# A change to a kernel

A Trainium2 kernel in Tile. Each change is traced through the code before it is run; then its result is given, and at the end why.

## The inputs

From the reference program:

~~~python
D_MODEL = 1024
BATCH = 1
SEQ = 1024
DEPTH = 2
DEC_BATCH = 1
DEC_SEQ = 256
PAST_LEN = 128
HEAD_DIM = 64
GRID_W = 64
ROPE_THETA = 10000.0
EPS = 1e-6
A_HEADS = D_MODEL // (2 * HEAD_DIM)
A_PATTERNS = ((128, 1), (512, 4), (2048, 16))
B_Q_HEADS = D_MODEL // (2 * HEAD_DIM)
B_KV_HEADS = B_Q_HEADS // 4
Q_BLOCK = 128
C_HEADS = D_MODEL // (2 * HEAD_DIM)
C_CHUNK = 64
D_GROUPS = D_MODEL // (2 * HEAD_DIM)
D_GROUP_DIM = HEAD_DIM
D_CHUNK = 128
D_FF = 4 * D_MODEL
N_EVEN = (DEPTH + 1) // 2
N_ODD = DEPTH // 2
A_W = A_HEADS * HEAD_DIM
B_QW = B_Q_HEADS * HEAD_DIM
B_KVW = B_KV_HEADS * HEAD_DIM
AB_IN = 3 * A_W + B_QW + 2 * B_KVW
AB_OUT = A_W + B_QW
C_W = C_HEADS * HEAD_DIM
D_W = D_GROUPS * D_GROUP_DIM
CD_IN = 4 * C_W + 4 * C_HEADS + 2 * D_W
CD_OUT = C_W + D_W
kernel_name = 'hybrid_bidir_encoder_dilated_gqa_mlstm_sgu'
_drawn_inputs = setup_inputs
def setup_inputs(seed: int = 0) -> dict:
    key = jax.random.key(seed)
    ks = jax.random.split(key, 24)
    def nrm(k, shape, scale):
        return jax.random.normal(k, shape, jnp.float32) * scale
    f_bias = jnp.linspace(3.0, 6.0, C_HEADS, dtype=jnp.float32)
    gate_bias = jnp.stack([nrm(ks[8], (N_ODD, C_HEADS), 0.1),
                           f_bias + nrm(ks[9], (N_ODD, C_HEADS), 0.1),
                           nrm(ks[10], (N_ODD, C_HEADS), 0.1),
                           f_bias + nrm(ks[11], (N_ODD, C_HEADS), 0.1)], axis=1)
    return {
        'x_prompt': nrm(ks[0], (BATCH, SEQ, D_MODEL), 1.0),
        'x_sample': nrm(ks[1], (DEC_BATCH, DEC_SEQ, D_MODEL), 1.0),
        'c_prompt': nrm(ks[2], (BATCH, D_MODEL), 1.0),
        'c_sample': nrm(ks[3], (DEC_BATCH, D_MODEL), 1.0),
        'w_in_ab': nrm(ks[4], (N_EVEN, D_MODEL, AB_IN), D_MODEL ** -0.5),
        'w_out_ab': nrm(ks[5], (N_EVEN, AB_OUT, D_MODEL), AB_OUT ** -0.5),
        'qk_norm_g': 1.0 + nrm(ks[6], (N_EVEN, 2, HEAD_DIM), 0.02),
        'w_in_cd': nrm(ks[7], (N_ODD, D_MODEL, CD_IN), D_MODEL ** -0.5),
        'w_out_cd': nrm(ks[12], (N_ODD, CD_OUT, D_MODEL), CD_OUT ** -0.5),
        'gate_bias': gate_bias,
        'mh_norm_g': 1.0 + nrm(ks[13], (N_ODD, C_HEADS, HEAD_DIM), 0.02),
        'sg_norm_g': 1.0 + nrm(ks[14], (N_ODD, D_W), 0.02),
        'w_spatial': nrm(ks[15], (N_ODD, D_GROUPS, D_CHUNK, D_CHUNK), D_CHUNK ** -0.5),
        'b_spatial': nrm(ks[16], (N_ODD, D_GROUPS, D_CHUNK), 0.02),
        'w_ada': nrm(ks[17], (DEPTH, D_MODEL, 6 * D_MODEL), D_MODEL ** -0.5),
        'b_ada': nrm(ks[18], (DEPTH, 6 * D_MODEL), 0.02),
        'norm_g': 1.0 + nrm(ks[19], (DEPTH, 4, D_MODEL), 0.02),
        'w_ff1': nrm(ks[20], (DEPTH, D_MODEL, D_FF), D_MODEL ** -0.5),
        'w_ff2': nrm(ks[21], (DEPTH, D_FF, D_MODEL), D_FF ** -0.5),
    }
def setup_inputs(seed=0):
    import zlib
    import numpy as np
    out = dict(_drawn_inputs(seed))
    spreads = {}
    factors = {'qk_norm_g': 8.0, 'mh_norm_g': 8.0, 'sg_norm_g': 8.0, 'b_spatial': 7.636}
    for name, (base, spread) in spreads.items():
        noise = np.random.default_rng([zlib.crc32(name.encode()), seed]).standard_normal(out[name].shape)
        drawn = base * np.exp(spread * noise) if base else spread * noise
        out[name] = jnp.asarray(drawn.astype(out[name].dtype))
    for name, factor in factors.items():
        out[name] = (out[name] * factor).astype(out[name].dtype)
    return out
~~~

## The kernel

This version passes the check below. Parts that the changes do not touch are left out, as marked.

~~~python
import math
from contextlib import ExitStack, contextmanager
import numpy as np
import concourse.bass as bass
import concourse.tile as tile
from concourse import mybir
F32 = mybir.dt.float32
F32R = mybir.dt.float32r
BF16 = mybir.dt.bfloat16
AF = mybir.ActivationFunctionType
OP = mybir.AluOpType
AX = mybir.AxisListType
PSUM = bass.MemoryType.PSUM
DRAM = bass.MemoryType.DRAM
P = 128
D = 1024
# ... lines 17 to 20 left out
HD = 64
# ... lines 22 to 35 left out
    for _ in steps(items, stages):
        pass
class Trunk:
    def __init__(self, tc, I, O):
        self.tc, self.nc, self.I, self.O = tc, tc.nc, I, O
    def f(self, ap):
        return ap.bitcast(F32)
# ... lines 43 to 52 left out
    def pool(self, stack, name, bufs=1, side=None, space=None):
        kw = {} if space is None else dict(space=space)
        return stack.enter_context(self.tc.tile_pool(name=name, bufs=bufs, side=side, reuse_waits="tile", **kw))
    def psums(self, stack, **tags):
        p = self.pool(stack, "psum", space=PSUM)
        self.ps = lambda tag: p.tile([P, tags[tag][0]], F32, name=tag, bufs=tags[tag][1])
    @contextmanager
    def after(self, *instructions):
        with ExitStack() as s:
            for i in instructions:
                s.enter_context(self.tc.issue_after(i.ins))
            yield
    def split(self, hi, lo, src, eng=None):
# ... lines 66 to 72 left out
    def misc(self, stack, b4, bx, side=None):
        p = self.pool(stack, "misc", side=side)
        self.t4 = lambda: p.tile([P, D], F32, name="w4", bufs=b4)
        self.tx = lambda: p.tile([P, D], F32, name="x", bufs=bx)
        self.trow = lambda n: p.tile([P, D], F32, name="row" + n, bufs=1)
    def bc_row(self, l, seg, g, name):
        b = self.trow(name)
        src = self.abg[l, seg]
# ... lines 81 to 84 left out
        self.nc.scalar.activation(junk, src, AF.Square, accum_out=ss)
# ... lines 86 to 105 left out
        ps = []
# ... lines 107 to 113 left out
    def pre3(self, st, t, l, seg, natural=False):
        nc = self.nc
        sl = self.natural(t) if natural else slice(t * P, (t + 1) * P)
        hi, lo = self.hT
        shift = self.shc[:, l, 0 if seg == SH1 else 1, group(t)]
        ps = st.pop(("ps", t))
# ... lines 120 to 123 left out
    def load_x(self, st, stage, t):
        x = st["x", t] = self.tx()
        src = self.rows(self.I["x_prompt"] if t < 8 else self.I["x_sample"], t) if stage == 0 else self.xd[stage][t]
# ... lines 127 to 135 left out
    def ada_setup(self, tag):
        nc, I = self.nc, self.I
        sp = self.small
        self.ident = sp.tile([P, P], F32, name="ident")
# ... lines 140 to 144 left out
        ps = self.ps(tag)
# ... lines 146 to 163 left out
    def ada(self, pool, w, l, seg, q, tag):
# ... lines 165 to 170 left out
        ps = self.ps(tag)
# ... lines 172 to 185 left out
        nc.vector.tensor_add(col, col, self.bcol[:, l, seg, None, :].to_broadcast([P, 2, KB]))
# ... lines 187 to 189 left out
        g = self.ncol[:, l, n, None, :].to_broadcast([P, 2, KB])
        if seg in (SC1, SC2):
            nc.vector.scalar_tensor_tensor(col, col, 1.0, g, op0=OP.add, op1=OP.mult)
# ... lines 193 to 195 left out
        nc.tensor.transpose(pr[:16, :P], col.rearrange("p g b -> p (g b)"), self.ident)
# ... lines 197 to 206 left out
    def w_raw(self, src, n):
        raw = self.rawp.tile([P, 1088], F32, name="raw", bufs=4)
        v = raw[:, :2 * n].rearrange("p (k n) -> p k n", k=2)
        self.nc.sync.dma_start(v, src.rearrange("(k p) n -> p k n", p=P))
        return v
    def w_piece(self, pool, raw, n, bufs, width=512, eng=None):
        hi = pool.tile([P, 2, width], F32R, name="wh", bufs=bufs)
        lo = pool.tile([P, 2, width], F32R, name="wl", bufs=bufs)
        self.split(hi[:, :, :n], lo[:, :, :n], raw, eng)
        return [(hi[:, i, :n], lo[:, i, :n]) for i in range(2)]
    def token_mm(self, outs, sl, w):
        nc = self.nc
        hi, lo = self.hT
        for k in range(KB):
            first, last = k == 0, k == KB - 1
            for i in range(2):
                for o, c in outs:
                    nc.tensor.matmul(o, hi[:, k, sl], w[k][i][:, c], start=first and i == 0, stop=False)
            for o, c in outs:
                nc.tensor.matmul(o, lo[:, k, sl], w[k][0][:, c], start=False, stop=last)
    def chunks(self, pool, specs, bufs, raws=None, width=512):
        halves = lambda n: [slice(0, n)] if n <= 512 else [slice(0, n // 2), slice(n // 2, n)]
        raws = raws or [self.w_raw(specs[0][0][256 * i:256 * i + 256], specs[0][1]) for i in range(4)]
        ready = [self.w_piece(pool, r, specs[0][1], bufs, width, self.nc.gpsimd if i % 2 else None) for i, r in enumerate(raws)]
        for j, (src, n, before, after) in enumerate(specs):
            w = [x for p in ready for x in p]
            nxt = specs[j + 1] if j + 1 < len(specs) else None
            ready, raws = [], []
            spare = bufs - 4
            for t in range(NT):
# ... lines 237 to 240 left out
                sl = slice(t * P, (t + 1) * P)
                outs = [(self.ps("z")[:, :c.stop - c.start], c) for c in halves(n)]
                self.token_mm(outs, sl, w)
# ... lines 244 to 247 left out
                after(t, [o for o, _ in outs])
                yield
    def rope(self, z, cos, sin, nh, half, t):
# ... lines 251 to 254 left out
        nc.vector.tensor_mul(v(a[:, :n]), v(z), cos[:, t, None, :].to_broadcast([P, nh, HD]))
        m = HD // (2 * half)
        if m == 1:
            s = lambda x: x.rearrange("p (h s d) -> p h s d", s=2, d=half)
            sn = sin[:, t, None, :].to_broadcast([P, nh, HD]).rearrange("p h (s d) -> p h s d", s=2)
            nc.vector.tensor_mul(s(b[:, :n]), s(z)[:, :, ::-1, :], sn)
        else:
            q = lambda x: x.rearrange("p (h m s d) -> p h m s d", m=m, s=2, d=half)
            sn = sin[:, t, None, :].to_broadcast([P, nh, HD]).rearrange("p h (m s d) -> p h m s d", m=m, s=2)
            for j in range(m):
# ... lines 265 to 284 stand in the diff
        nc, I, tc = self.nc, self.I, self.tc
        self.zd = {n: self.dram.tile([P, NT, w], F32, name="z" + n)
                   for n, w in (("qb", 512), ("vb", P), ("qa", 512), ("ka", 512), ("va", 512))}
        with ExitStack() as s:
            self.psums(s, z=(512, 4), tr=(512, 2), M=(512, 2))
            tb = self.pool(s, "tab")
# ... lines 291 to 293 left out
            s1 = s.enter_context(ExitStack())
            self.misc(s1, 1, 2)
            t2p = self.pool(s1, "t2")
            self.t2 = lambda: t2p.tile([P, 512], F32, name="w2", bufs=3)
            self.ada_setup("M")
# ... lines 299 to 303 left out
            for i, x in enumerate(todo):
# ... lines 305 to 307 left out
                self.ada(ap, w[i], *x, "M")
# ... lines 309 to 314 left out
            raws = [self.w_raw(I["w_in_ab"][256 * i:256 * i + 256, 1536:2048], 512) for i in range(4)]
            self.load_x(st, 0, 1)
            tabs = {}
            def table(n, tag):
                tabs[n] = tb.tile([P, NT, HD], F32, name=n, tag=tag)
                nc.sync.dma_start(tabs[n], I[n])
# ... lines 321 to 323 left out
            nc.sync.dma_start(gains[:, 0:2], I["qk_norm_g"][None].to_broadcast([P, 2, HD]))
            def tables():
# ... lines 326 to 330 left out
                for i, n in enumerate("qk"):
                    for tt, g in (("cosB", i), ("sinB", 2 + i)):
                        tabs[tt + n] = tabs[tt] if i else tb.tile([P, NT, HD], F32, name=tt + n, tag=tt[:3] + "A")
                        nc.gpsimd.tensor_mul(tabs[tt + n], tabs[tt], gains[:, g, None, :].to_broadcast([P, NT, HD]))
# ... lines 335 to 341 left out
            def norm(z, nh):
                sq = self.t2()
                nc.scalar.activation(sq[:, :nh * HD], z, AF.Square)
                r = self.small.tile([P, 8], F32, name="rb", bufs=3)
                nc.vector.tensor_reduce(r[:, :nh], sq[:, :nh * HD].rearrange("p (h d) -> p h d", d=HD),
                                        axis=AX.X, op=OP.add)
                self.rstd(r[:, :nh], HD)
                return r
            def scaled(a, r, nh):
                v = a[:, :nh * HD].rearrange("p (h d) -> p h d", d=HD)
                nc.gpsimd.tensor_mul(v, v, r[:, :nh].unsqueeze(2).to_broadcast([P, nh, HD]))
# ... lines 353 to 367 left out
                if t == 0:
                    table("cosA", "cosA")
                    table("sinA", "sinA")
            kds = {}
            def kvb(t, z):
                z = z[0]
# ... lines 374 to 380 stand in the diff
                nc.scalar.activation(v[:, :P], z[:, P:2 * P], AF.Copy)
                nc.sync.dma_start(self.zd["vb"][:, t], v[:, :P])
            def va(t, z):
                v = self.t2()
                nc.scalar.activation(v, z[0], AF.Copy)
                nc.sync.dma_start(self.zd["va"][:, t], v)
            def ra(name):
                def f(t, z):
                    nc.sync.dma_start(self.zd[name][:, t], self.rope(z[0], tabs["cosA"], tabs["sinA"], 8, 32, t))
                return f
            w = I["w_in_ab"]
            specs = [(w[:, 1536:2048], 512, before_qb, qb), (w[:, 2048:2304], 256, before_kvb, kvb),
                     (w[:, 0:512], 512, None, ra("qa")), (w[:, 512:1024], 512, None, ra("ka")),
                     (w[:, 1024:1536], 512, None, va)]
            steps = self.chunks(wp, specs, 4, raws)
            for _ in range(NT):
                next(steps)
            s1.close()
            t2p = self.pool(s, "t2")
            self.t2 = lambda: t2p.tile([P, 512], F32, name="w2", bufs=5)
# ... lines 401 to 403 left out
            ada = self.ada_steps(ap, self.segs[:n], "M")
            for i, _ in enumerate(steps):
                if i >= 10:
                    next(ada, None)
            for _ in ada:
                pass
    def attention0(self):
        nc, I, tc = self.nc, self.I, self.tc
        self.oT = [self.dram.tile([P, KB, P], F32, name=f"oT{t}") for t in range(NT)]
        with ExitStack() as s:
            self.psums(s, S=(1024, 2), T=(512, 2), O=(512, 1), M=(512, 1))
# ... lines 415 to 420 left out
            for n, m in (("mask1", mask1), ("mask2", mask2), ("mask_s", masks)):
                nc.sync.dma_start(m, I[n])
# ... lines 423 to 432 left out
            def k_unit(u):
                cols = slice(u * P, (u + 1) * P)
                K = self.k_tiles(kp) if u % 2 == 0 else self.k_tiles(self.kbp)
                def load(t):
                    kt = ap.tile([P, P], F32, name="kt", bufs=3)
# ... lines 438 to 444 stand in the diff
                        for X in K:
                            b = X.rearrange("p h (b n) -> p h b n", n=P)
                            for i in range(2):
                                nc.gpsimd.tensor_copy(b[:, i, NT + h].rearrange("p (c n) -> p c n", n=32),
                                                      self.f(b[:, i, 4 * h:4 * h + 4, off:off + 32]))
                return (*K, v_tile("a", cols)), load, step
# ... lines 451 to 454 left out
            def q_split(it):
                qs = ap.tile([P, 2, 2, HD], F32R, name="qs")
                src = it["q"].rearrange("p (h d) -> p h d", d=HD)
                nc.gpsimd.tensor_copy(qs[:, :, 0], src)
                it["split"] = nc.gpsimd.tensor_sub(qs[:, :, 1], src, self.f(qs[:, :, 0]))
                it["qs"] = qs
            def q_trans(it):
                ps = self.ps("M")
                for h in range(2):
                    nc.tensor.transpose(ps[:, h * P:(h + 1) * P], self.f(it["qs"][:, h]).rearrange("p a d -> p (a d)"), self.ident)
# ... lines 465 to 467 left out
            def scores(it, h):
                br, t = it["br"], it["t"]
                K, kh = it["K"], it["kh"][h]
# ... lines 471 to 485 left out
                for i in range(2):
                    for o, p in outs:
                        nc.tensor.matmul(o, it["QS"][:, h], blk(K[i])[:, p], start=(i == 0), stop=(i == 1))
                pe = ap.tile([P, 8, P], F32, name="pe", bufs=3)
                st = ap.tile([P, 4], F32, name="st", bufs=8)
                if br == "a":
# ... lines 492 to 496 left out
                    for (o, p), mk in zip(outs, masks_):
                        m = o.shape[1]
                        nc.vector.tensor_tensor_reduce(pe[:, c:c + m], o, mk, 1.0, init, op0=OP.add, op1=OP.min,
# ... lines 500 to 502 left out
                    it["exp"] = nc.scalar.activation(pe[:, :n], pe[:, :n], AF.Exp, bias=init, scale=-1.0, accum_out=st[:, 2:3])
                else:
                    nc.vector.tensor_reduce(st[:, 0:1], S[:, :n].rearrange("p b n -> p (b n)"), axis=AX.X, op=OP.min)
                    nc.scalar.activation(pe[:, :n], S[:, :n], AF.Exp, bias=st[:, 0:1], scale=-1.0, accum_out=st[:, 2:3])
                it["pe", h], it["sum", h], it["n"] = pe, st[:, 2:3], n
            def trans(it, h):
                n = it["n"]
                pT = it["pT", h] = ap.tile([P, 8, P], F32, name="pT", bufs=4)
                for b0 in range(0, n, 4):
                    m = min(4, n - b0)
                    ps = pb(self.ps("T"))
                    for b in range(m):
                        nc.tensor.transpose(ps[:, b], it["pe", h][:, b0 + b], self.ident)
                    if h == 1 and b0 + m == n:
                        nc.vector.tensor_copy(pT[:, b0:b0 + m], ps[:, :m])
                    else:
                        nc.scalar.activation(pT[:, b0:b0 + m], ps[:, :m], AF.Copy)
                if h == 1:
                    rc = ap.tile([P, 2], F32, name="rc", bufs=4)
                    for i in range(2):
                        nc.vector.reciprocal(rc[:, i:i + 1], it["sum", i])
                    rb = it["rb"] = ap.tile([P, 2, HD], F32, name="rb2", bufs=2)
                    nc.gpsimd.tensor_copy(rb, rc.unsqueeze(2).to_broadcast([P, 2, HD]))
# ... lines 526 to 535 left out
                r = self.ps("M")
# ... lines 537 to 561 left out
            ada = self.ada_steps(self.pool(sa, "ada1", side="right"), self.segs[30:], "M")
            for i in range(N + 2):
                if i < first[1]:
                    if i % 4 == 3:
                        next(ada, None)
                elif i == first[1]:
                    for _ in ada:
                        pass
# ... lines 570 to 579 left out
                if it:
                    u = it["unit"]
                    it["K"] = Ks[u]
# ... lines 583 to 592 left out
                    if u > 0 and i % 4 == 3:
                        with self.after(items[i]["split"], items[i - 1]["exp"]):
                            next(self.w_out, None)
# ... lines 596 to 608 left out
    def w_out_steps(self, src, order):
# ... lines 610 to 612 left out
        def load():
            if len(raws) < len(todo):
                _, i, c = todo[len(raws)]
                raws.append(self.w_raw(src[256 * i:256 * i + 256, c * 512:c * 512 + 512], 512))
        for _ in range(4):
# ... lines 618 to 624 left out
    def mix_out(self, l):
        nc = self.nc
        with ExitStack() as s:
# ... lines 628 to 635 left out
            def split(t):
                if l == 0:
                    if t == 0:
                        self.split(*h0, r0)
                    else:
                        self.split(hi[:, :, tok(t)], lo[:, :, tok(t)], self.f(lo[:, :, tok(t)]))
                else:
# ... lines 643 to 649 stand in the diff
                    ov = o.rearrange("p b (h d) -> p b h d", d=HD)
# ... lines 651 to 663 stand in the diff
                    return
                v = st.pop(("v", t))
                ps = self.ps("h").rearrange("p (b n) -> p b n", b=4)
                for b in range(4):
                    nc.tensor.transpose(ps[:, b], v[:, b], self.ident)
                self.split(hi[:, 0:4, tok(t)], lo[:, 0:4, tok(t)], ps)
            ks = [(k + 4 * l) % KB for k in range(KB)]
            def mm(t, part=None):
                if part is None:
                    part = range(4 if ("ps", t) in st else 0, KB)
                ps = st["ps", t] = st["ps", t] if ("ps", t) in st else self.ps("y")
                xh, xl = h0 if t == 0 and l == 0 else (x[:, :, tok(t)] for x in (hi, lo))
                for k in [ks[i] for i in part]:
                    first, last = k == ks[0], k == ks[-1]
                    for i in range(2):
                        for c in range(2):
                            nc.tensor.matmul(ps[:, c * 512:c * 512 + 512], xh[:, k], w[k, c][i],
                                             start=first and i == 0, stop=False)
                    for c in range(2):
                        nc.tensor.matmul(ps[:, c * 512:c * 512 + 512], xl[:, k], w[k, c][0], start=False, stop=last)
                if KB - 1 in part:
                    self.post1(st, t, st.pop(("ps", t)))
# ... lines 686 to 698 left out
            if l == 0:
                ring = lambda t: self.rawp.tile([P, 1088], t, name="raw", bufs=4)[:, :D].rearrange("p (k n) -> p k n", k=KB)
# ... lines 701 to 710 left out
            for i, _ in enumerate(steps(range(NT), [(split, 0), (mm, 1), (transposed, 0), (post, 2)])):
# ... lines 712 to 717 left out
    HD_IX = dict(S3=0, A11=1, S1=2, S2=3, A22=4, A12=5, S4=6)
    WD_IX = dict(T1=0, T3=1, T4=2, T2=3)
    def w1_load(self, l, g):
        r = self.rawp.tile([P, 1088], F32, name="raw", bufs=4)[:, :D]
        self.nc.sync.dma_start(r, self.I["w_ff1"][l, g].rearrange("p k n -> p (k n)"))
        return r
    def w_half(self, src, eng=None):
        i = self.w_slot = (self.w_slot + 1) % 6
        w = [self.w1p[i // 4].tile([P, 512], F32R, name=f"w1{x}{i}", bufs=1) for x in "hl"]
        self.split(*w, src, eng)
        return w
    def up(self, o, w, x, start=True, stop=True):
        k4 = [y.rearrange("p (k n) -> p k n", k=4) for y in w]
        for k in range(4):
            hi, lo = x(k)
            for i, (a, b) in enumerate(((k4[0], hi), (k4[0], lo), (k4[1], hi))):
                self.nc.tensor.matmul(o, a[:, k], b, start=(start and k == 0 and i == 0), stop=(stop and k == 3 and i == 2))
# ... lines 735 to 737 left out
    def up_plain(self, o, w, c, m):
        for half in range(2):
            self.up(o, w[half], self.hcols(half, c, m), start=half == 0, stop=half == 1)
    def mlp_up(self, l):
        nc, I = self.nc, self.I
# ... lines 743 to 746 left out
        with ExitStack() as s:
# ... lines 748 to 754 left out
            H, V = {}, {}
# ... lines 756 to 782 left out
            mov = dict(B11=self.hcols(0, 0, 512), B21=self.hcols(1, 0, 512), B22=self.hcols(1, 512, 512), T1=self.hcols(0, 512, 512))
# ... lines 784 to 788 left out
                    r = self.rawp.tile([P, 1088], F32, name="raw", bufs=4)[:, :D]
# ... lines 790 to 805 left out
            def operands(q):
# ... lines 807 to 809 left out
                S1, S2, S4 = part(), part(), part()
# ... lines 811 to 815 left out
            def store_h(q):
                h1, h2, S1, S2, S4 = H.pop(q)
# ... lines 818 to 822 left out
            raw, W = {}, {}
# ... lines 824 to 826 left out
            def w_sums(q):
                v = nc.vector
                A11, A12, A21, A22 = blocks(q)
                S1, S4 = wsum(), wsum()
# ... lines 831 to 835 left out
            def w_block(q, n):
                src = blocks(q)[("A11", "A12", "A21", "A22").index(n)] if n[0] == "A" else raw[q][n]
                W[q, n] = self.w_half(src)
            def load_w(q):
                raw[q] = [self.w1_load(l, 2 * q + g) for g in range(2)]
# ... lines 841 to 866 left out
            for h in H[0]:
                nc.scalar.activation(h, h, AF.Square)
# ... lines 869 to 880 left out
            for h in H[1]:
                nc.scalar.activation(h, h, AF.Square)
            for q in range(2, self.N_PAIRS):
                H[q] = h1, h2 = hid(), hid()
                C12, C21, C22 = h1[:, rgt], h2[:, lft], h2[:, rgt]
                w = lambda n: W.pop((q, n)) if n[0] == "S" else W[q, n]
# ... lines 887 to 895 left out
                self.up(P1, w("A11"), mov["B11"])
                nc.scalar.activation(h1[:, lft], P1, AF.Copy)
                nc.scalar.activation(C12, P1, AF.Copy)
# ... lines 899 to 901 left out
                self.up(P6, w("S2"), mov["T2"])
                nc.vector.tensor_add(C12, C12, P6)
# ... lines 904 to 907 left out
                self.up(P2, w("A12"), mov["B21"])
                nc.vector.tensor_add(h1[:, lft], h1[:, lft], P2)
                prepare(q, "S4")
                nc.scalar.activation(h1[:, lft], h1[:, lft], AF.Relu)
                P7 = self.ps("u")
                self.up(P7, w("S3"), mov["T3"])
                nc.vector.tensor_add(C21, C12, P7)
                sums_v(q)
                prepare(q + 1, "A11")
                P4 = self.ps("u")
# ... lines 918 to 933 stand in the diff
            store_h(last)
    def mlp_down(self, l):
        nc, I = self.nc, self.I
        hi, lo = self.hT
        lft, rgt = slice(0, 512), slice(512, 1024)
        with ExitStack() as s:
# ... lines 940 to 947 left out
            w2 = lambda q, g, c: I["w_ff2"][l, (2 * q + g) * P:(2 * q + g + 1) * P, c]
            sums = lambda n: lambda q: self.wd[q][:, self.WD_IX[n]]
            def fetch(st):
                n = len(st["q"])
                if "src" in st:
                    m = P * len(st["tiles"])
                    st["s"] = sraw()[:, :n * m]
                    for i, q in enumerate(st["q"]):
                        nc.sync.dma_start(st["s"][:, i * m:i * m + m], st["src"](q))
                st["w"] = self.rawp.tile([P, 1088], F32, name="raw", bufs=4)[:, :n * 512]
                for i, q in enumerate(st["q"]):
                    nc.sync.dma_start(st["wdst"](st["w"]) if "wdst" in st else st["w"][:, i * 512:i * 512 + 512], st["wsrc"](q))
            def prep(st):
                if "src" in st:
# ... lines 962 to 964 left out
            def three(ps, o, sl, w, first, last):
                nc.tensor.matmul(ps, o[0][:, sl], w[0], start=first, stop=False)
                nc.tensor.matmul(ps, o[0][:, sl], w[1], start=False, stop=False)
                nc.tensor.matmul(ps, o[1][:, sl], w[0], start=False, stop=last)
            def run(todo, more, mm, hook):
# ... lines 970 to 974 left out
                for i, st in enumerate(todo):
# ... lines 976 to 979 left out
                    mm(st)
# ... lines 981 to 986 left out
            C12 = lambda j: y[j + 5][:, rgt]
            C21 = lambda j: y[j][:, lft]
            C22 = lambda j: y[j][:, rgt]
            add = nc.vector.tensor_add
            def e1(j, ps):
                nc.scalar.activation(C11(j), ps, AF.Copy)
                nc.scalar.activation(C12(j), ps, AF.Copy)
            def e5(j, ps):
                add(C22(j), C21(j), ps)
                add(C12(j), C12(j), ps)
            prods = [("A11", lambda q: w2(q, 0, lft), e1),
                     ("S2", sums("T2"), lambda j, ps: add(C12(j), C12(j), ps)),
                     ("S3", sums("T3"), lambda j, ps: add(C21(j), C12(j), ps)),
                     ("S1", sums("T1"), e5),
                     ("A22", sums("T4"), lambda j, ps: add(C21(j), C21(j), ps)),
                     ("S4", lambda q: w2(q, 1, rgt), lambda j, ps: add(C12(j), C12(j), ps))]
            part = lambda a, c=slice(0, 640): lambda q: self.hd[q][:, self.HD_IX[a], c]
            todo = [dict(tiles=range(5), src=part(a), wsrc=f, q=[q], e=e) for a, f, e in prods for q in range(Q)]
            for tiles, n in ((range(0, 3), 1), (range(3, 5), 2)):
                c = slice(tiles[0] * P, (tiles[-1] + 1) * P)
                todo += [dict(tiles=tiles, src=part("A12", c), wsrc=lambda q: w2(q, 1, lft), q=list(range(q, q + n)),
                              e=lambda j, ps: add(C11(j), C11(j), ps)) for q in range(0, Q, n)]
            wv = I["w_in_cd"][:, 1024:1280]
# ... lines 1010 to 1033 left out
            def mm(x):
                first, last = x["q"][0] == 0, x["q"][-1] == Q - 1
                if first:
                    cur["ps"] = {}
                m = len(x["tiles"])
                for i, j in enumerate(x["tiles"]):
                    if first:
                        cur["ps"][j] = self.ps("d")
                    for n, w in enumerate(x["W"]):
                        three(cur["ps"][j], x["o"], slice((n * m + i) * P, (n * m + i + 1) * P), w,
                              first and n == 0, last and n == len(x["W"]) - 1)
                    if last:
                        x["e"](j, cur["ps"][j])
            def hook(i):
# ... lines 1048 to 1055 left out
                if done:
                    for _ in cur.get("other", ()):
                        pass
                    cur["other"] = steps(done, finish)
                elif i >= 5 * Q and (i % 2 or i >= 7 * Q):
                    next(cur["other"], None)
            run(todo, more, mm, hook)
            if l == 1:
                for _ in cur["other"]:
                    pass
# ... lines 1066 to 1070 left out
            for _ in range(2):
                next(cur["other"])
            for t in range(NT):
                ps = self.ps("d")[:, :256]
                sl = slice(t * P, (t + 1) * P)
                self.token_mm([(ps, slice(0, 256))], sl, w)
                o = sraw()[:, :256]
                nc.scalar.activation(o, ps, AF.Copy)
                nc.sync.dma_start(self.vd[sl, 0:256], o)
                next(cur["other"], None)
    def mlp(self, l):
        with ExitStack() as s:
# ... lines 1083 to 1085 left out
    def proj1(self, keep):
        nc, I, tc = self.nc, self.I, self.tc
# ... lines 1088 to 1091 left out
        with ExitStack() as s:
# ... lines 1093 to 1102 left out
            nc.sync.dma_start(mh, I["mh_norm_g"][None, :].to_broadcast([P, 512]))
            nc.sync.dma_start(sg, I["sg_norm_g"][None, :].to_broadcast([P, 512]))
            nc.gpsimd.memset(gt, 0.0)
            nc.sync.dma_start(bsp, I["b_sp"])
            st = dp.tile([P, NT, 6], F32, name="st6")
            mv = dp.tile([P, NT, 2], F32, name="mv")
            mixd = [self.dram.tile([P, 512], F32, name=f"mix{t}") for t in range(NT)]
            gen, mix, late = {}, {}, {}
            def v(t, z):
                o = t2()[:, :256]
                nc.scalar.activation(o, z[0], AF.Copy)
                nc.sync.dma_start(self.vd[t * P:(t + 1) * P, 256:512], o)
                if t == 0:
# ... lines 1116 to 1124 stand in the diff
                x = vt[:, i]
                nc.scalar.activation(x[:, 0:272], z[0], AF.Gelu_apprx_tanh)
                nc.scalar.activation(x[:, 272:512], z[1][:, :240], AF.Gelu_apprx_tanh)
                nc.vector.tensor_copy(gt[:, t].rearrange("p f (a b) -> p f a b", b=8)[:, :, 0:5:4, :],
                                      z[1][:, 240:272].rearrange("p (f a b) -> p f a b", f=2, a=2))
                nc.vector.bn_stats(st[:, t], x)
                nc.vector.bn_aggr(mv[:, t], st[:, t])
                if t in (5, 9):
                    late.pop("mix")()
# ... lines 1134 to 1137 left out
                for j in range(n):
                    x = vt[:, j]
                    nc.vector.tensor_scalar(x, x, mv[:, t0 + j, 0:1], mv[:, t0 + j, 1:2], op0=OP.subtract, op1=OP.mult)
                    nc.gpsimd.tensor_mul(x, x, sg)
                def mixing():
                    m = [t2() for _ in range(n)]
# ... lines 1144 to 1154 left out
                late["mix"] = mixing
                if t == 9:
                    gen["g"] = self.gates(gt, keep)
            def load_mix(t):
                for i in (range(2) if t == 0 else range(t + 1, min(t + 2, NT))):
                    mix[i] = t2()
                    nc.sync.dma_start(mix[i], mixd[i])
            def u(t, z):
                x = t2()
# ... lines 1164 to 1175 stand in the diff
                for b in range(4):
                    nc.tensor.transpose(ps[:, b], x[:, b * P:(b + 1) * P], self.ident)
                d = mix[t]
# ... lines 1179 to 1191 stand in the diff
            def raw(i):
                _, c0, _, b = blocks[i]
                r = self.rawp.tile([P, 1088], F32, name="raw", bufs=4)[:, :D].rearrange("p (k n) -> p k n", k=KB)
                nc.sync.dma_start(r, w[:, c0 + b * P:c0 + (b + 1) * P].rearrange("(k p) n -> p k n", p=P))
                return r
# ... lines 1197 to 1201 left out
            raws = [raw(i) for i in range(3)]
            pieces = [piece(raws[i]) for i in range(2)]
            for i, (dst, _, sc, b) in enumerate(blocks):
                if i + 3 < 8:
                    raws.append(raw(i + 3))
# ... lines 1207 to 1217 left out
                for j, (o, c, n) in enumerate(outs):
                    if j == 1:
                        nc.vector.tensor_scalar(dst[:, b, c:c + n], o, sc, None, op0=OP.mult)
                    else:
                        nc.scalar.activation(dst[:, b, c:c + n], o, AF.Copy, scale=sc)
    def gates(self, gt, keep):
        nc, I, tc = self.nc, self.I, self.tc
# ... lines 1225 to 1237 left out
        for f in range(2):
            for d in range(2):
                nc.sync.dma_start(bias[32 * d:32 * d + 8, f:f + 1], I["gate_bias"][2 * d + f][:, None])
        sf = keep.tile([104, R], F32, name="sf")
        nc.sync.dma_start(sf, I["sel"])
        nc.vector.tensor_copy(sel, sf)
        for d in range(2):
            nc.gpsimd.tensor_copy(selp[:, 4 * d:4 * d + 4],
                                  sf[:, 32 * d:32 * d + 8].rearrange("r (p h) -> r p h", h=2).unsqueeze(3)
                                  .to_broadcast([104, 4, 2, HD]))
        scr = self.gscr
        gi, gf, u, w = (scr[:R, i] for i in range(4))
        for f, dst in ((0, gi), (1, gf)):
            for t0 in range(0, NT, 4):
                m = min(4, NT - t0)
                ps = self.ps("tr").rearrange("p (t n) -> p t n", n=P)
                for t in range(m):
                    nc.tensor.transpose(ps[:R, t], gt[:, t0 + t, f], self.ident)
                nc.vector.tensor_scalar(c3(dst)[:, t0:t0 + m], ps[:R, :m], bias[:, f:f + 1], None, op0=OP.add)
        yield
        nc.scalar.activation(u, gf, AF.Abs)
        nc.scalar.activation(u, u, AF.Exp, scale=-1.0)
        yield
        nc.scalar.activation(u, u, AF.Ln, bias=1.0)
        nc.vector.scalar_tensor_tensor(gf, gf, 0.0, u, op0=OP.min, op1=OP.subtract)
# ... lines 1263 to 1267 left out
        nc.vector.tensor_tensor_scan(u[FW], w[FW], gf[FW], 0.0, op0=OP.mult, op1=OP.add)
        yield
        nc.vector.tensor_tensor_scan(u[BW, ::-1], w[BW, ::-1], gf[BW, ::-1], 0.0, op0=OP.mult, op1=OP.add)
# ... lines 1271 to 1276 left out
        M = gf
        nc.gpsimd.memset(M, 0.0)
        yield
        nc.vector.tensor_tensor_scan(M[FW], w[FW], a[FW], 0.0, op0=OP.add, op1=OP.max)
# ... lines 1281 to 1284 left out
        for x, src in ((AL, M), (bL, b)):
# ... lines 1286 to 1315 left out
        nc.scalar.activation(w, w, AF.Exp, scale=-1.0)
# ... lines 1317 to 1323 left out
        ps = self.ps("tr")
# ... lines 1325 to 1329 left out
        nc.scalar.activation(w, w, AF.Exp, scale=-1.0)
# ... lines 1331 to 1340 left out
    def mlstm(self):
        nc, I, tc = self.nc, self.I, self.tc
        ident = self.ident
        v65 = lambda x: x.rearrange("p (b e) -> p b e", e=65)
        with ExitStack() as s:
# ... lines 1346 to 1382 left out
            def decays(t0):
# ... lines 1384 to 1386 left out
                for d in range(2):
                    for hp in range(4):
# ... lines 1389 to 1391 left out
                        for i in range(2):
                            r = 32 * d + 2 * hp + i
                            nc.tensor.matmul(ps[:, i].rearrange("p b n -> p (b n)"),
                                             self.sel[:, r:r + 1].to_broadcast([104, P]), self.R1[:, tok],
                                             start=False, stop=(i == 1))
                        for i in range(2):
                            r = 32 * d + 2 * hp + i
                            for j in range(2):
                                nc.scalar.activation(DT[j][:, d, 4 * i + hp], ps[:, i, j], AF.Exp,
# ... lines 1401 to 1425 left out
            def scores(t):
                sl = slice(t * P, (t + 1) * P)
                DT = st["DT", t]
                S = [self.ps("S").rearrange("p (b n) -> p b n", n=P) for _ in range(2)]
                for b in range(4):
                    for i in range(2):
                        r = slice(64 * i, 64 * i + 64)
                        nc.tensor.matmul(S[i][:, b], self.kT[r, b, sl], self.qT[r, b, sl], start=True, stop=True)
                for i in range(2):
                    Dv = DT[:, :, 4 * i:4 * i + 4]
                    nc.vector.tensor_mul(Dv, Dv, S[i].unsqueeze(1).to_broadcast([P, 2, 4, P]))
            def out(t):
# ... lines 1438 to 1442 left out
                for d in range(2):
                    Cd = C if d == 0 else Cb[t]
                    for a in range(2):
# ... lines 1446 to 1454 left out
                        st["copy"] = nc.scalar.activation(ns[:, d, 4 * a:4 * a + 4], v65(n[:, 0:260]), AF.Copy)
# ... lines 1456 to 1459 left out
            def final(t):
# ... lines 1461 to 1463 left out
                nc.vector.scalar_tensor_tensor(de, den, -1.0, den, op0=OP.mult, op1=OP.max)
                em = self.cols[:, t, 1].rearrange("p (a b) -> p a b", b=8)[:, 0:5:4]
                nc.vector.tensor_max(de, de, em)
                nc.vector.reciprocal(de, de)
                hh = ns[:, :, :, 0:64]
                nc.vector.tensor_mul(hh, hh, de.unsqueeze(3).to_broadcast([P, 2, 8, HD]))
                o = o2[t % 2]
                st["sum"] = nc.gpsimd.tensor_add(o.rearrange("p (h d) -> p h d", d=HD), hh[:, 0], hh[:, 1])
# ... lines 1472 to 1478 stand in the diff
    def new_hT(self, stack, name, side=None):
        p = self.pool(stack, name, side=side)
        lo = p.tile([P, KB, NTOK], F32R, name="hTl")
        self.hT = p.tile([P, KB, NTOK], F32R, name="hTh"), lo
    def build(self, upto=99):
        nc, I, tc = self.nc, self.I, self.tc
        with ExitStack() as s:
            self.small = self.pool(s, "small")
            self.rawp = self.pool(s, "raw")
            self.dram = self.pool(s, "dram", space=DRAM)
            self.xd = {i: [self.dram.tile([P, D], F32, name=f"x{i}_{t}") for t in range(NT)] for i in (1, 3)}
# ... lines 1490 to 1492 left out
            kb = s.enter_context(ExitStack())
            self.kbp = self.pool(kb, "kb")
            self.start()
            w = s.enter_context(ExitStack())
            self.woutp = [self.pool(w, "wout0", side="right")]
            self.wout_stack = w
            self.w_out = self.w_out_steps(I["w_out_ab"], (0, 1, 2, 3))
# ... lines 1500 to 1504 left out
            h = s.enter_context(ExitStack())
# ... lines 1506 to 1508 left out
            k = s.enter_context(ExitStack())
# ... lines 1510 to 1512 left out
            w = s.enter_context(ExitStack())
            self.woutp = [self.pool(w, "wout0")]
            self.w_out = self.w_out_steps(I["w_out_cd"], (2, 3, 0, 1))
# ... lines 1516 to 1522 left out
    def mixed(self, l, h, side, w, upto):
        with ExitStack() as s:
            self.new_hT(h, f"hT{l + 1}", side)
            with ExitStack() as s1:
                self.w1p, self.w_slot = [self.pool(s1, "wff1", side=side)], -1
                self.ffw = {}
                with ExitStack() as s2:
# ... lines 1530 to 1578 left out
def layout(inputs):
    a = {k: np.ascontiguousarray(v) for k, v in inputs.items()}
    out = dict(
# ... lines 1582 to 1588 left out
        w_vg=np.ascontiguousarray(np.concatenate(
# ... lines 1590 to 1596 left out
def kernel(**inputs):
# ... lines 1598 to 1601 left out
    I = {k: nc.dram_tensor("in_" + k, a.shape, mybir.dt.from_np(a.dtype), kind="ExternalInput").ap()
# ... lines 1603 to 1610 left out
~~~

## The check

Each version is built for the chip and then run in the instruction-level simulator with its race detector on. The run must end, and the outputs must be finite and agree with the reference within bounds. A version can fail by a data race, a semaphore race, a deadlock, NaN or inf, wrong values, a read of memory that it has not written, or a refusal by the build. The simulator fills memory that was never written with NaN and refuses most reads of bytes that still belong to an earlier tile. Tile gives a tile its slot at its first write; tiles of one tag take their slots in the order in which the code first writes them, while other ready work may be reordered; a deadlock over slots is found when the kernel is built. The race detector takes semaphore waits and drains, with what follows from them, as order. Queue order serves between TensorE's matmuls and transposes, except in the row-tile case below; on another engine it does not order a compute instruction's write after an earlier compute instruction's read, whatever the distance. It also counts as data races, when nothing orders them, two engines on one PSUM bank and 32-partition quadrant, reads included; two matmuls from different row tiles of one tiling mode into one bank and quadrant; and two Pool instructions in which different Q7 cores both read or both write the same 16 partitions, the cores being counted from each operand's start partition. A wait on an engine's compute instruction covers its earlier compute instructions. Most reads of SBUF or PSUM bytes last written under another tensor's name are refused, padding included.

## Change 1, to the kernel above

~~~diff
--- before.py
+++ after.py
@@ -265,20 +265,17 @@
                 nc.vector.tensor_mul(q(b[:, :n])[:, :, j], q(z)[:, :, j, ::-1, :], sn[:, :, j])
         nc.gpsimd.tensor_add(a[:, :n], a[:, :n], b[:, :n])
         return a
-    def k_split(self, kd, k):
-        src = k.rearrange("p (h d) -> p h d", d=HD).unsqueeze(2).to_broadcast([P, 2, 2, HD])
-        self.nc.gpsimd.tensor_copy(kd[:, :, 0].bitcast(F32R), src)
-        self.nc.gpsimd.tensor_sub(kd[:, :, 1], src, kd[:, :, 0])
+    def k_twice(self, kd, k):
+        self.nc.gpsimd.tensor_copy(kd, k.rearrange("p (h d) -> p h d", d=HD).unsqueeze(2).to_broadcast([P, 2, 2, HD]))
         return kd
     def k_trans(self, kd, ps, K, t):
         nc = self.nc
-        ps = ps.rearrange("p (b n) -> p b n", n=P)
+        ps = ps[:, :2 * P].rearrange("p (b n) -> p b n", n=P)
         for h in range(2):
-            for i in range(2):
-                nc.tensor.transpose(ps[:, 2 * i + h], kd[:, h, i].rearrange("p a d -> p (a d)"), self.ident)
+            nc.tensor.transpose(ps[:, h], kd[:, h].rearrange("p a d -> p (a d)"), self.ident)
         sl = slice(t * P, (t + 1) * P)
-        nc.scalar.activation(K[0][:, :, sl], ps[:, 0:2], AF.Copy, scale=-0.125)
-        nc.vector.tensor_scalar(K[1][:, :, sl], ps[:, 2:4], -0.125, None, op0=OP.mult)
+        nc.scalar.activation(K[0][:, :, sl], ps, AF.Copy, scale=-0.125)
+        nc.vector.scalar_tensor_tensor(K[1][:, :, sl], ps, -0.125, self.f(K[0][:, :, sl]), op0=OP.mult, op1=OP.subtract)
     def k_tiles(self, pool, bufs=1):
         return [pool.tile([P, 2, NTOK + 2 * P], F32R, name=n, bufs=bufs) for n in ("KH", "KL")]
     def start(self):
@@ -374,7 +371,7 @@
                 r = norm(z[:, :P], 2)
                 a = self.rope(z[:, :P], tabs["cosBk"], tabs["sinBk"], 2, 16, t)
                 scaled(a, r, 2)
-                kds[t] = self.k_split(t2p.tile([P, 2, 2, 2, HD], F32, name="kd", bufs=3), a[:, :P])
+                kds[t] = self.k_twice(t2p.tile([P, 2, 2, HD], F32, name="kd", bufs=3), a[:, :P])
                 for u in ([t - 2] if t > 1 else []) + ([t - 1, t] if t == NT - 1 else []):
                     self.k_trans(kds[u], self.ps("tr"), self.KB, u)
                 v = self.t2()
@@ -438,7 +435,7 @@
                     nc.sync.dma_start(kt, self.zd["ka"][:, t, cols])
                     return kt
                 def step(t, kt):
-                    self.k_trans(self.k_split(ap.tile([P, 2, 2, 2, HD], F32, name="kd"), kt), self.ps("M"), K, t)
+                    self.k_trans(self.k_twice(ap.tile([P, 2, 2, HD], F32, name="kd"), kt), self.ps("M"), K, t)
                     if t in (3, 7):
                         h = t // 4
                         off = 96 * (1 - h)
@@ -643,7 +640,7 @@
                     self.split(hi[:, 4:8, tok(t)], lo[:, 4:8, tok(t)], self.f(lo[:, 4:8, tok(t)]))
                     o, g = (self.f(x[:, 0:4, tok(t)]) for x in (lo, hi))
                     sq = self.ps("h")
-                    nc.scalar.activation(sq.rearrange("p (b n) -> p b n", b=4), o, AF.Square)
+                    square = nc.scalar.activation(sq.rearrange("p (b n) -> p b n", b=4), o, AF.Square)
                     r = self.small.tile([P, 8], F32, name="rb", bufs=3)
                     nc.vector.tensor_reduce(r, sq.rearrange("p (h d) -> p h d", d=HD), axis=AX.X, op=OP.add)
                     self.rstd(r, HD)
@@ -651,13 +648,15 @@
                     v = self.rawp.tile([P, 1088], F32, name="raw", bufs=4)[:, :512].rearrange("p (b n) -> p b n", b=4)
                     nc.vector.tensor_mul(v.rearrange("p b (h d) -> p b h d", d=HD), ov,
                                          r.rearrange("p (b h) -> p b h", h=2).unsqueeze(3).to_broadcast([P, 4, 2, HD]))
-                    nc.vector.tensor_mul(v, v, g)
+                    gated = nc.vector.tensor_mul(v, v, g)
                     st["v", t] = v
                 if t == 0:
-                    if l == 1:
-                        mm(0, range(4))
-                    for _ in self.w_out:
-                        pass
+                    with ExitStack() as e:
+                        if l == 1:
+                            mm(0, range(4))
+                            e.enter_context(self.after(square, gated))
+                        for _ in self.w_out:
+                            pass
                 self.load_x(st, 2 * l, t)
             def transposed(t):
                 if l == 0:
@@ -918,16 +917,19 @@
                 self.up(P4, w("A22"), mov["T4"])
                 store_v(q)
                 prepare(q + 1, "A12", "A21")
-                P5 = self.ps("u")
+                P5, P3 = self.ps("u"), self.ps("u")
+                if q == 2:
+                    self.up(P3, w("S4"), mov["B22"])
+                    nc.vector.tensor_add(C12, C12, P3)
                 self.up(P5, w("S1"), mov["T1"])
                 nc.vector.tensor_add(C22, C21, P5)
                 nc.vector.tensor_add(C12, C12, P5)
                 nc.vector.tensor_add(C21, C21, P4)
                 prepare(q + 1, "A22", "sums", "S2")
                 squares(q, 1)
-                P3 = self.ps("u")
-                self.up(P3, w("S4"), mov["B22"])
-                nc.vector.tensor_add(C12, C12, P3)
+                if q > 2:
+                    self.up(P3, w("S4"), mov["B22"])
+                    nc.vector.tensor_add(C12, C12, P3)
                 prepare(q + 1, "S3")
                 squares(q, 0)
             operands(last)
@@ -1116,9 +1118,15 @@
                     nc.sync.dma_start(wsp, I["w_sp"])
             def og(t, z):
                 o = t2()
-                nc.scalar.activation(o, z[0], AF.Sigmoid)
+                nc.scalar.activation(o, z[0], AF.Exp, scale=-1.0)
+                nc.vector.tensor_scalar(o, o, 1.0, None, op0=OP.add)
+                nc.vector.reciprocal(o, o)
                 nc.gpsimd.tensor_mul(o, o, mh)
                 nc.sync.dma_start(self.ogd[t * P:(t + 1) * P], o)
+                if t == 0:
+                    late.pop("mix")()
+                for _ in range(3):
+                    next(gen["g"], None)
             def vg(t, z):
                 i = t % 4
                 vt = vn[t // 4 % 2]
@@ -1164,12 +1172,11 @@
                 nc.scalar.activation(x, z[0], AF.Gelu_apprx_tanh)
                 nc.vector.tensor_mul(x, x, mix[t])
                 late["u", t] = x
-                if t == 0:
-                    late.pop("mix")()
+                if t > 0:
+                    u_trans(t - 1)
                 else:
-                    u_trans(t - 1)
-                for _ in range(3):
-                    next(gen["g"], None)
+                    for _ in gen["g"]:
+                        pass
             def u_trans(t):
                 x = late.pop(("u", t))
                 ps = self.ps("tr").rearrange("p (b n) -> p b n", n=P)
@@ -1179,13 +1186,11 @@
                 nc.vector.tensor_copy(d, ps.rearrange("p b n -> p (b n)"))
                 nc.sync.dma_start(self.oT[t][:, 4:8].rearrange("p b n -> p (b n)"), d)
             w = I["w_in_cd"]
-            specs = [(w[:, 1280:1536], 256, None, v), (w[:, 1536:2048], 512, None, og),
-                     (I["w_vg"], 544, None, vg), (w[:, 2080:2592], 512, load_mix, u)]
+            specs = [(w[:, 1280:1536], 256, None, v), (I["w_vg"], 544, None, vg),
+                     (w[:, 1536:2048], 512, None, og), (w[:, 2080:2592], 512, load_mix, u)]
             for _ in self.chunks(wp, specs, 4, width=544):
                 pass
             u_trans(NT - 1)
-            for _ in gen["g"]:
-                pass
             self.qT = keep.tile([P, 4, NTOK], F32, name="qT", tag="big0")
             self.kT = keep.tile([P, 4, NTOK], F32, name="kT", tag="big1")
             blocks = [(self.qT, 0, 1.0, b) for b in range(4)] + [(self.kT, 512, 0.125, b) for b in range(4)]
@@ -1472,7 +1477,7 @@
                 q = nc.gpsimd if t == NT - 1 else nc.sync
                 q.dma_start(self.hcd[t * P:(t + 1) * P], o)
             def weights(t):
-                if t % 2 == 0 and t < 8:
+                if t < 4:
                     with self.after(st["sum"], st["copy"]):
                         next(self.w_out)
             pipeline(range(NT), [(load, 1), (pair, 1), (scores, 2), (out, 3), (final, 4), (weights, 4)])
~~~

### Trace

1. Hunks in diff order.
 - (a) `k_split` becomes `k_twice`: one Pool copy into `kd` [P,2,2,HD], half its former size. `k_trans` makes two transposes into 256 columns of one bank. ScalarE writes `K[0]`, and VectorE writes `K[1]` from PSUM and `K[0]`.
 - (b, c) The two callers (`kvb`, `step`) take the smaller `kd` tile, tag "kd".
 - (d, e) `mix_out`: `square` and `gated` are named. For l == 1 the rest of `self.w_out` is traced under `self.after(square, gated)`. Tag "raw" (4 slots) is concerned.
 - (f) `mlp_up`: at q == 2 the P3 product and its add move before P5. Tag "u".
 - (g, h, i) `proj1`: sigmoid becomes exp, add, reciprocal. Spec order becomes v, vg, og, u. The third `mixing` and the gate steps move from `u` to `og`.
 - (j) `mlstm`: `weights` fires at t = 0..3 instead of 0, 2, 4, 6.

2. `k_twice` shapes. `k` is [P,128], viewed as [P,2,64], unsqueezed at 2 and broadcast to [P,2,2,64]; `kd` has the same shape. `kd[:, h]` merges to [P,128], and each fp32 transpose fills 128 columns. Two make 256 columns, 1 KiB of a 2 KiB bank, and `ps[:, :2 * P]` viewed as [P,2,128] matches `K[0][:, :, sl]`. Every column read was just written by a transpose.

3. Is the new `K[1]` operation legal, and is it ordered against ScalarE on the same bank? The Trainium skill's PSUM page allows a VectorE instruction one tensor input from PSUM; here `ps` is PSUM and `self.f(K[0][:, :, sl])` is SBUF. Both engines read one bank, which would collide if simultaneous, but VectorE reads the `K[0]` that ScalarE writes in its `ps`-reading instruction. That read after write puts a wait between them.

4. Values in `K`. Formerly `K[0]` was the rounded k times -0.125 and `K[1]` the remainder times -0.125. Now `K[0]` is the rounding of -0.125 k, and `K[1]` is -0.125 k minus what was actually stored. A power of two commutes with the rounding, so the pair is the same. Signs agree: `op0=OP.mult, op1=OP.subtract` gives (ps * -0.125) - K0. Both outputs are F32R tiles, as the score matmuls need.

5. `kd` lifetimes. In `kvb` at t = 0, 1 only a copy is made; at t = 5 `kds[5]` is made and `kds[3]` transposed; at t = 9, units 7, 8, 9 are transposed. Three live tiles, three slots: `kds[2]` was consumed at t = 4, before `kds[5]` is written. In `step` the "kd" slot is released by the transposes traced just after it.

6. `mix_out` names. `square` and `gated` are bound in the l == 1 branch of the same `split(t)` before `if t == 0`; for l == 0 they are never touched. `mm(0, range(4))` uses k = 4..7, rows i = 2, 3 of order (2,3,0,1): the first four pieces. `weights` still calls `next` four times, so those entries exist as before.

7. Can the new edges close a cycle through "raw"? Eight raws exist in all, four loaded ahead. On entry up to four may be unconsumed, filling the tag. `v` at t = 0 is a raw tile, first written by the `tensor_mul` before `gated`. If every remaining slot were released only by a VectorE subtraction, which now follows `gated`, then `v` would wait on the subtraction, the subtraction on `gated`, and `gated` on `v`: a deadlock the build would find.

8. Evidence on that cycle. The generator's consuming lines and the body of `split(hi, lo, src, eng)` are left out, so neither the engine nor the number of raws outstanding is printed. The other two places that pace the generator name Pool and ScalarE: `items[i]["split"]` with `["exp"]`, and `st["sum"]` with `st["copy"]`. `chunks` alternates Pool with the default for the pieces of its first spec. A Pool release gets no edge here, since `square` is ScalarE and `gated` VectorE, so it would free a slot for `v`. A ScalarE read follows only `square`, which needs `o` and a PSUM tile and not `v`. The printed lines thus show a cycle only if no release is on Pool or ScalarE alone and all four slots are held. This stays an open risk, not a finding.

9. `mlp_up`, q == 2. `prepare(q, "S4")` stands earlier in the same trip, so `W[2,"S4"]` exists; `w("S4")` pops it once, since the later product is under `if q > 2`. With P4 live, P3 is written, added to C12 and released before P5 needs anything more, so even two "u" slots suffice. P4's add comes after `C22 = C21 + P5`, as before. The only printed read of C12 between the old and new places is the add of P5 into C12 itself: `C22` uses C21 and P5. C12 receives the same terms in another order. For q > 2 instruction order is unchanged; the earlier `ps("u")` call takes no slot until its first write.

10. `proj1` order, run through. `vg` sets `late["mix"]` at t = 3, 7, 9 and pops it at t = 5 and t = 9, the latter before the third is set. `gen["g"]` is made at `t == 9`. `og(0)` now follows, pops the third `mixing`, and steps the gates three per tile; `next(..., None)` tolerates exhaustion. `u(0)` pops nothing and drains the rest of the gates. Each key is written before it is popped.

11. Memory in that order. `gt` is complete after `vg(9)` before the gates read it. `mixd[8]` and `mixd[9]` are written in `og(0)`, before `load_mix` reads them. `wsp` is loaded in `v(0)`, the first spec still, ahead of the first `mixing` at `vg(5)`. `bsp`, `sg` and `mh` are loaded before the loop. `mixing` still precedes the first gate step, so `vn` and `self.gscr` keep their order. `qT` and `kT` are created after the gates end, at `u(0)`. Width 544 fits `w_raw`: 2 * 544 = 1088.

12. The new sigmoid. ScalarE reads `z[0]` from PSUM with scale -1 and writes SBUF; VectorE adds 1.0 and takes the reciprocal in place; Pool multiplies SBUF by SBUF. 1/(1+exp(-z)) is right, overflow needs z below about -88, and the projections are of unit order. The ScalarE page puts measured exp error at 165 ULP, small beside the bounds expected. Tile supplies the waits for the in-place chain on `o`.

13. `mlstm`: in the stage list `final` at 4 precedes `weights` at 4, so `st["sum"]` and `st["copy"]` exist at t = 0. Four steps over four trips take the same raws, only sooner.

14. Weighing: no printed line shows a wrong value, unwritten read or unordered access. The riskiest new PSUM access is `K[1]` reading the bank ScalarE reads, closed by its read of `K[0]`. The remaining risk is the build-time cycle through "raw" and `gated`, dependent on unseen engine choices; the printed pairings with Pool speak against it. The forecast is that the version should pass, with deadlock the likeliest failure.

Verdict before the run: it passes the check (chance of passing: 69 in 100).

### Result

The version deadlocked.

~~~text
DeadlockException: Deadlock detected!
Tile raw_22553 (needed by I-22554, InstTensorTensor from kernel.py::649) is waiting for a slot of tag 'raw' (without tag= or offset=, a tile's tag is its name) of pool 'raw' (bufs=4); all of that tag's slots are held by raw_21687, raw_21852, raw_21934, raw_22099.
Tile y_22780 (needed by I-22781, InstMatmult from kernel.py::679) is waiting for a slot of tag 'y' (without tag= or offset=, a tile's tag is its name) of pool 'psum' (bufs=2); all of that tag's slots are held by y_22556, y_22668.
Tile x_22666 (needed by I-22667, InstDMACopy from kernel.py::127) is waiting for a slot of tag 'x' (without tag= or offset=, a tile's tag is its name) of pool 'misc' (bufs=2); all of that tag's slots are held by x_22597, x_22618.
Tile rowG_23554 (needed by I-23555, InstDMACopy from kernel.py::81) is waiting for a slot of tag 'rowG' (without tag= or offset=, a tile's tag is its name) of pool 'misc' (bufs=1); all of that tag's slots are held by rowG_22540.
Tile rowA_23556 (needed by I-23557, InstDMACopy from kernel.py::81) is waiting for a slot of tag 'rowA' (without tag= or offset=, a tile's tag is its name) of pool 'misc' (bufs=1); all of that tag's slots are held by rowA_22542.
If the tiles on a line above must be live at the same time, raise bufs= for their tag or give some of them another tag.
  line 1611, in kernel: with tile.TileContext(nc) as tc:
~~~

## Trying a fix

Step 7 found this cycle. The message's `raw_22553` is `v`, first written at line 649; the four other raws hold its slots, and their VectorE reads queue behind `gated`. The edge must leave from a VectorE instruction traced before `v`: the `tensor_reduce` needs no raw slot.

~~~diff
--- before.py
+++ after.py
@@ -643,5 +643,5 @@
                     square = nc.scalar.activation(sq.rearrange("p (b n) -> p b n", b=4), o, AF.Square)
                     r = self.small.tile([P, 8], F32, name="rb", bufs=3)
-                    nc.vector.tensor_reduce(r, sq.rearrange("p (h d) -> p h d", d=HD), axis=AX.X, op=OP.add)
+                    summed = nc.vector.tensor_reduce(r, sq.rearrange("p (h d) -> p h d", d=HD), axis=AX.X, op=OP.add)
                     self.rstd(r, HD)
                     ov = o.rearrange("p b (h d) -> p b h d", d=HD)
@@ -649,5 +649,5 @@
                     nc.vector.tensor_mul(v.rearrange("p b (h d) -> p b h d", d=HD), ov,
                                          r.rearrange("p (b h) -> p b h", h=2).unsqueeze(3).to_broadcast([P, 4, 2, HD]))
-                    gated = nc.vector.tensor_mul(v, v, g)
+                    nc.vector.tensor_mul(v, v, g)
                     st["v", t] = v
                 if t == 0:
@@ -655,5 +655,5 @@
                         if l == 1:
                             mm(0, range(4))
-                            e.enter_context(self.after(square, gated))
+                            e.enter_context(self.after(square, summed))
                         for _ in self.w_out:
                             pass
~~~

`summed` needs only `square` and an "rb" tile, so the weight splits can run after it and release raw slots for `v`. The remaining work stays behind one ScalarE and one VectorE instruction of the norm. No tile is added and no count changes. The risks are a left-out dependence of the reduction on the weights, and a fault in another hunk that the build's deadlock hid; both look small. Chance of passing: 84 in 100.

The patched version passed the check.

The run confirms that moving the VectorE edge from `gated` to `summed` removes the cycle; the patched version was not run on a chip. That the splits read the raws on VectorE is inferred, since the body of `split` is left out; the patch bears it out, since it changes only the instruction that VectorE work waits for. The try says that the edge "must leave" from a VectorE instruction traced before `v`, which is too strict: what matters is that the instruction does not wait for `v`. The patch cures the fault and keeps the `square` edge. It gives up holding the VectorE part of the weight work behind the two multiplications of `v`. The other hunks passed only together.

## Why change 1 failed

The deciding rule is that a tile waits at its first write for a free slot of its tag, as the message reports, while `issue_after` holds back traced instructions on the named instruction's own engine. Before the change `v` used the same tag, but the splits had no edge to the gating product, so they could run and free a slot first.

On a chip. The build stops while the instructions are being ordered, so no program exists and nothing reaches a chip.

On a chip. The build stops while the instructions are being ordered, so no program exists and nothing reaches a chip.

The trace in hindsight. Step 7 drew the right cycle, step 8 left it open, and step 14 weighed it too lightly. "The printed lines thus show a cycle only if no release is on Pool or ScalarE alone and all four slots are held" was left as a condition, and step 14 let "the printed pairings with Pool speak against it". That took the pacing in `attention0` and `mlstm` for evidence about `mix_out`. The new pair is `square` on ScalarE and `gated` on VectorE; the edge to `gated` does something only if part of the remaining work issues on VectorE, so naming it points to the engine that closes the cycle.

The slot count was within reach too: step 7 had eight raws with four loaded ahead, and step 13 had four steps taken, so four remain, equal to `bufs=4`. Step 7's "up to four" could have been made exactly four. Step 14 rightly named deadlock as the likeliest failure. The patched version passed with the `square` edge and the pacing in `mlstm` left as they were, so the choice of the VectorE instruction decided the case.

To carry over. When a change issues a generator's work after a given instruction, check whether that instruction writes a tile of the same tag whose slots only the generator's work releases, or waits for one that does. Count the slots held at that point, and take the pair named in the edge as the clue to the engines concerned.
